# A change to a kernel

A Trainium2 kernel in raw Bass. Each change is traced through the code before it is run; then its result is given, and at the end why.

## The inputs

From the reference program:

~~~python
D_MODEL = 1024
BATCH = 1
SEQ = 256
DEPTH = 2
D_MIX = D_MODEL
POOL_WIDTH = D_MIX // 4
POOL_WINDOWS = (2, 4, 8, 16)
POOL_GROUP = POOL_WIDTH // len(POOL_WINDOWS)
QK_NOPE = 128
QK_ROPE = 64
V_HEAD = 128
ATTN_WIDTH = D_MIX - POOL_WIDTH
N_HEADS = ATTN_WIDTH // V_HEAD
Q_LORA = 384
KV_LORA = 256
IN_WIDTH = POOL_WIDTH + Q_LORA + KV_LORA + QK_ROPE
ROPE_THETA = 10000.0
Q_BLOCK = 128
N_EXPERTS = 64
TOP_K = 8
N_GROUPS = 8
TOPK_GROUPS = 4
D_EXPERT = D_MODEL // 4
ROUTED_SCALE = 2.5
DISPATCH_BLOCK = 256
DEEPNORM_ALPHA = (2.0 * DEPTH) ** 0.25
DEEPNORM_BETA = (8.0 * DEPTH) ** -0.25
LN_EPS = 1e-5
RMS_EPS = 1e-6
kernel_name = "hybrid_pool_mla_moe_deepnorm_adaln"
_drawn_inputs = setup_inputs
def setup_inputs(seed: int = 0) -> dict:
    key = jax.random.key(seed)
    ks = jax.random.split(key, 26)
    L, D, E, F = DEPTH, D_MODEL, N_EXPERTS, D_EXPERT
    def nrm(k, shape, scale):
        return jax.random.normal(k, shape, jnp.float32) * scale
    return {
        "x": nrm(ks[0], (BATCH, SEQ, D), 1.0),
        "c": nrm(ks[1], (BATCH, D), 1.0),
        "positions": (jnp.arange(SEQ, dtype=jnp.int32)[None, :]
                      + jax.random.randint(ks[2], (BATCH, 1), 0, 4096, dtype=jnp.int32)),
        "w_ada": nrm(ks[3], (L, D, 6 * D), D ** -0.5),
        "b_ada": nrm(ks[4], (L, 6 * D), 0.01),
        "w_in": nrm(ks[5], (L, D, IN_WIDTH), D ** -0.5),
        "q_norm_g": 1.0 + nrm(ks[6], (L, Q_LORA), 0.01),
        "kv_norm_g": 1.0 + nrm(ks[7], (L, KV_LORA), 0.01),
        "w_uq": nrm(ks[8], (L, Q_LORA, N_HEADS * (QK_NOPE + QK_ROPE)), Q_LORA ** -0.5),
        "w_ukv": nrm(ks[9], (L, KV_LORA, N_HEADS * (QK_NOPE + V_HEAD)), KV_LORA ** -0.5),
        "w_pool": nrm(ks[10], (L, len(POOL_WINDOWS), POOL_GROUP, POOL_GROUP), POOL_GROUP ** -0.5),
        "pool_scale": 1.0 + nrm(ks[11], (L, POOL_WIDTH), 0.1),
        "w_out": nrm(ks[12], (L, D_MIX, D), DEEPNORM_BETA * D_MIX ** -0.5),
        "ln1_g": 1.0 + nrm(ks[13], (L, D), 0.01),
        "ln1_b": nrm(ks[14], (L, D), 0.01),
        "w_router": nrm(ks[15], (L, D, E), D ** -0.5),
        "router_bias": nrm(ks[16], (L, E), 0.01),
        "w_exp_gate": nrm(ks[17], (L, E, D, F), D ** -0.5),
        "w_exp_up": nrm(ks[18], (L, E, D, F), D ** -0.5),
        "w_exp_down": nrm(ks[19], (L, E, F, D), DEEPNORM_BETA * F ** -0.5),
        "w_sh_gate": nrm(ks[20], (L, D, F), D ** -0.5),
        "w_sh_up": nrm(ks[21], (L, D, F), D ** -0.5),
        "w_sh_down": nrm(ks[22], (L, F, D), DEEPNORM_BETA * F ** -0.5),
        "ln2_g": 1.0 + nrm(ks[23], (L, D), 0.01),
        "ln2_b": nrm(ks[24], (L, D), 0.01),
    }
def setup_inputs(seed=0):
    import zlib
    import numpy as np
    out = dict(_drawn_inputs(seed))
    spreads = {}
    factors = {'q_norm_g': 7.072, 'kv_norm_g': 4.11}
    for name, (base, spread) in spreads.items():
        noise = np.random.default_rng([zlib.crc32(name.encode()), seed]).standard_normal(out[name].shape)
        drawn = base * np.exp(spread * noise) if base else spread * noise
        out[name] = __import__('jax').numpy.asarray(drawn.astype(out[name].dtype))
    for name, factor in factors.items():
        out[name] = (out[name] * factor).astype(out[name].dtype)
    return out
~~~

## The kernel

This version passes the check below. Parts that the changes do not touch are left out, as marked.

~~~python
from contextlib import ExitStack
import numpy as np
import concourse.bass as bass
# ... lines 4 to 9 stand in the diff
AX_X = mybir.AxisListType.X
NT = 2
T = NT * P
D = 1024
KT = D // P
L = 2
WINDOWS = (2, 4, 8, 16)
POOL = 256
QL, KVL, ROPE, NOPE, VH = 384, 256, 64, 128, 128
HALF = ROPE // 2
H = 6
INW = POOL + QL + KVL + ROPE
HW = INW // 2
QW = NOPE + ROPE
# ... lines 24 to 30 stand in the diff
ROUTED = 2.5
SCALE = float(QW) ** -0.5
# ... lines 33 to 54 stand in the diff
    c[:, C_ID:C_ID + P] = np.eye(P)
    causal = np.where(i[:, None] >= i[None, :], 0.0, NEG)
    c[:, C_MASK:C_MASK + P] = causal
# ... lines 58 to 67 stand in the diff
        inside = (t[:, None] <= t[None, :]) & (t[:, None] > t[None, :] - w)
        band[k] = inside / np.minimum(t + 1, w)[None, :] - np.eye(T)
    first = band[:, :P, :].transpose(1, 0, 2).reshape(P, -1)
    second = band[:, P:, P:].transpose(1, 0, 2).reshape(P, -1)
    return c, np.ascontiguousarray(np.concatenate([first, second], axis=1).astype(np.float32))
def decoder_trunk(nc, x, c, positions, w_ada, b_ada, w_in, q_norm_g, kv_norm_g, w_uq, w_ukv, w_pool,
                  pool_scale, w_out, ln1_g, ln1_b, w_router, router_bias, w_exp_gate, w_exp_up,
                  w_exp_down, w_sh_gate, w_sh_up, w_sh_down, ln2_g, ln2_b, consts_dram, band_dram, out):
    mod_dram = nc.dram_tensor("mod_rows", (L, 6 * D), F32, kind="Internal").ap()
    ds = bass.ds
    with ExitStack() as ctx:
        ctx.enter_context(nc.allow_non_contiguous_dma(reason="short vectors laid on partitions"))
        def sb(name, cols, dt=F32, rows=P):
            return ctx.enter_context(nc.sbuf_tensor(name, [rows, cols], dt))
        def sem(name):
# ... lines 83 to 89 stand in the diff
        rows = sb("rows", 5 * D)
        temp = sb("temp", 2 * D)
# ... lines 92 to 100 stand in the diff
        g_row, lng_row, lnb_row, sc_row, sh_row = (rows[:, i * D:(i + 1) * D] for i in range(5))
# ... lines 102 to 108 stand in the diff
        upper = const[:, C_UP:C_UP + P]
        ones = const[:, C_ONE:C_ONE + P]
        freq = const[:, C_FREQ:C_FREQ + HALF]
        def gate_w(s):
            return ring[:, s * SLOT_W:s * SLOT_W + KT * F].rearrange("p (k f) -> p k f", k=KT)
        def up_w(s):
            return ring[:, s * SLOT_W + KT * F:s * SLOT_W + 2 * KT * F].rearrange("p (k f) -> p k f", k=KT)
        def down_w(s):
            return ring[:, s * SLOT_W + 2 * KT * F:(s + 1) * SLOT_W].rearrange("p (k d) -> p k d", k=FT)
        def gate_up(s):
            return ring[:, s * SLOT_W:s * SLOT_W + 2 * KT * F].rearrange("p (q k f) -> p q k f", q=2, k=KT)
# ... lines 120 to 148 left out
        mt = [0]
        def moe(n):
            mt[0] += n
# ... lines 152 to 172 stand in the diff
        score = rt(0).rearrange("p (j e) -> p j e", j=NT)
        choice = rt(128).rearrange("p (j e) -> p j e", j=NT)
# ... lines 175 to 178 left out
        cmp2 = rt(640).rearrange("p (j a b) -> p j a b", j=NT, a=NG)
        masked = rt(768).rearrange("p (j e) -> p j e", j=NT)
# ... lines 181 to 190 stand in the diff
        eps_rms = small[:, 5:6]
        bn = small[:, 16:40].rearrange("p (j s) -> p j s", j=NT)
# ... lines 193 to 202 left out
        ubase = small[0:1, 108:109]
# ... lines 204 to 210 left out
        ps = ctx.enter_context(nc.psum_tensor("ps", [P, 8, 512], F32))
        acc3 = ps[:, 0:4, :].rearrange("p (j h) n -> p j h n", j=NT)
        B_F, B_T, B_0, B_1 = 4, 5, 6, 7
# ... lines 214 to 216 left out
        lat_ready krp_ready band_in tm_done tm_ready lat_done latT_ready krT_done krT_ready vec_in wpool_in pool_done
        pool_ready w2_in jobs_done jobsA_ready jobsD_ready qr_ready qrT_done qrT_ready scores_done s_ready
# ... lines 219 to 237 stand in the diff
                eng.sem_inc(s[n], B0)
            for n in twice.split():
                eng.sem_inc(s[n], 2 * B0)
            for one in ones:
                eng.sem_inc(one, 1)
        @block.sync
        def _(sp):
            sp.dma_start(c8, c.rearrange("b (k p) -> (b k) p", p=P)).then_inc(s["c_in"], 16)
            sp.dma_start(const[:, :], consts_dram).then_inc(s["consts_in"], 16)
            sp.dma_start(posi, positions.rearrange("b (j p) -> p (b j)", p=P)).then_inc(s["pos_in"], 16)
            sp.dma_start(x3, x.rearrange("b (j p) d -> p (b j) d", p=P)).then_inc(s["x_in"], 16)
            def ada_tiles(l, first, end):
                for t in range(first, end):
                    part, kt = divmod(t, KT)
                    sp.wait_ge(ada_used[t % ADA_BUFS], l * ADA_USES + t // ADA_BUFS + 1)
                    src = w_ada[ds(l, 1), kt * P:(kt + 1) * P, part * ADA_W:(part + 1) * ADA_W]
                    sp.dma_start(ada[t % ADA_BUFS], src.rearrange("a p (g n) -> p (a g) n", g=4)).then_inc(ada_landed[t % ADA_BUFS], 16)
            def ada_bias(l, part):
                src = b_ada[ds(l, 1), part * ADA_W:(part + 1) * ADA_W]
                for g in range(4):
                    sp.dma_start(mod_bias[part][32 * g:32 * g + 32, :],
                                 src[:, g * 512:(g + 1) * 512].to_broadcast([32, 512])).then_inc(s["bias_in"], 16)
            def store_mod(l, part):
                sp.wait_ge(s["mod_val_ready"], l * 3 + part + 1)
                dst = mod_dram[ds(l, 1), part * ADA_W:(part + 1) * ADA_W].rearrange("a (g n) -> (a g) n", g=4)
                sp.dma_start(dst, mod_val[part][0:P:32, :]).then_inc(s["mod_written"], 16)
# ... lines 264 to 283 stand in the diff
                sp.wait_ge(s["layer_ready"], l + 1)
                ada_bias(l, 1)
# ... lines 286 to 303 left out
                mod_row(g_row, 2, s["rows1_in"])
                ada_tiles(l, 20, 24)
# ... lines 306 to 329 stand in the diff
        @block.tensor
        def _(pe):
            mm = nc.tensor.matmul
            tr = nc.tensor.transpose
# ... lines 334 to 337 left out
            tr(ps[:, 4, 0:KT], c8, ident[0:KT, 0:KT]).then_inc(s["cT_done"], 1)
# ... lines 339 to 348 left out
            with pe.Fori(0, L) as l:
# ... lines 350 to 499 left out
                pe.wait_ge(s["sh_landed"], (l + 1) * 48)
# ... lines 501 to 505 left out
                last.then_inc(s["sh_up_done"], 1)
                pe.wait_ge(s["sel_ready"], l + 1)
# ... lines 508 to 515 stand in the diff
                        for half in range(2):
# ... lines 517 to 541 stand in the diff
                            pe.wait_ge(s["y1_ready"], b)
# ... lines 543 to 590 stand in the diff
            fn(sinv, ang, ACT.Sin)
            fn(cosv, red, ACT.Sin).then_inc(s["rope_ready"], 1)
            with act.Fori(0, L) as l:
# ... lines 594 to 616 left out
                for n in range(2, 12):
                    act.wait_ge(s["jobs_done"], l * 12 + n + 1)
                    b = ps[:, 2 + n % 6, :]
                    if n < 5:
                        dst, src = qT3[:, 2 * (n - 2):2 * (n - 2) + 2, :], b.rearrange("p (h t) -> p h t", h=2)
                    elif n < 8:
                        dst, src = kT3[:, 2 * (n - 5):2 * (n - 5) + 2, :], b.rearrange("p (h t) -> p h t", h=2)
# ... lines 624 to 648 left out
                def norm(which):
# ... lines 650 to 652 left out
                    for j in range(NT):
                        fn(t3[:, j, :], t3[:, j, :], ACT.Identity, scale=rstd[:, j:j + 1], bias=nmr[:, j:j + 1]).then_inc(s["ln_norm"], 1)
                norm(0)
                for b in range(4):
                    act.wait_ge(s["h2T_done"], l * 4 + b + 1)
                    fn(xT3[:, 2 * b:2 * b + 2, :], ps[:, 4 + b, :].rearrange("p (k t) -> p k t", k=2), ACT.Copy).then_inc(s["h2T_ready"], 1)
                act.wait_ge(s["logits_done"], l + 1)
                fn(score.rearrange("p j e -> p (j e)"), ps[:, 4, 0:NT * E], ACT.Exp, scale=-1.0).then_inc(s["esc_ready"], 1)
                act.wait_ge(s["sh_up_done"], l + 1)
                fn(shsil, ps[:, 5, :], ACT.Silu).then_inc(s["shsil_ready"], 1)
# ... lines 663 to 674 stand in the diff
                        act.wait_ge(s["mid_ready"], b)
# ... lines 676 to 732 stand in the diff
            for j in range(NT):
                ins = v.tensor_scalar(ang[:, j, :], freq, posf[:, j:j + 1], None, ALU.mult)
# ... lines 735 to 752 left out
            with dve.Fori(0, L) as l:
                def link(ins, own=False):
                    links[1] += 1
                    ins.then_inc(s["dve_link"], 1)
                    dve.wait_ge(s["dve_link"], l * DVE_LINKS + links[1])
                    if own:
                        passed(dve)
                def mod_value(part, plus_one):
                    dve.wait_ge(ada_used[(part * KT + KT - 1) % ADA_BUFS], l * ADA_USES + (part * KT + KT - 1) // ADA_BUFS + 2)
                    dve.wait_ge(s["bias_in"], (l * 3 + part + 1) * 64)
                    first = v.tensor_tensor(mod_val[part], ps[:, 7, :], mod_bias[part], ALU.add)
# ... lines 764 to 861 left out
                for k in range(NT * NG):
                    ins = v.max(t2[:, k, :], ch[:, k, :])
# ... lines 864 to 870 left out
                for j in range(NT):
                    ins = v.tensor_tensor(cmp2[:, j], cmp2[:, j], lower, ALU.mult)
# ... lines 873 to 882 left out
                for j in range(NT):
                    ins = v.max(top8[:, j, :], masked[:, j, :])
                link(ins, own=True)
                for j in range(NT):
                    ins = v.match_replace(sel[:, j, :], top8[:, j, :], masked[:, j, :], -3e38)
                link(ins)
                v.tensor_tensor(sel, sel, masked, ALU.not_equal).then_inc(s["sel_ready"], 1)
# ... lines 890 to 893 left out
                for j in range(NT):
                    v.tensor_scalar(G[:, j, :], G[:, j, :], grec[:, j:j + 1], ROUTED, ALU.mult, ALU.mult)
                dve.wait_ge(s["shsil_ready"], l + 1)
# ... lines 897 to 934 stand in the diff
                norm(1)
                link(v.tensor_copy(std, rstd))
            assert links[1] == DVE_LINKS, links
            dve.sem_inc(s["layer_ready"], 1)
# ... lines 939 to 955 left out
~~~

## The check

Each version is built for the chip and then run in the instruction-level simulator with its race detector on. The run must end, and the outputs must be finite and agree with the reference within bounds. A version can fail by a data race, a semaphore race, a deadlock, NaN or inf, wrong values, a read of memory that it has not written, or a refusal by the build. The simulator fills memory that was never written with NaN and refuses most reads of bytes that still belong to an earlier tile. The race detector takes semaphore waits and drains, with what follows from them, as order. Queue order serves between TensorE's matmuls and transposes, except in the row-tile case below; on another engine it does not order a compute instruction's write after an earlier compute instruction's read, whatever the distance. It also counts as data races, when nothing orders them, two engines on one PSUM bank and 32-partition quadrant, reads included; two matmuls from different row tiles of one tiling mode into one bank and quadrant; and two Pool instructions in which different Q7 cores both read or both write the same 16 partitions, the cores being counted from each operand's start partition. A wait on an engine's compute instruction covers its earlier compute instructions. Most reads of SBUF or PSUM bytes last written under another tensor's name are refused, padding included.

## Change 1, to the kernel above

~~~diff
--- before.py
+++ after.py
@@ -4,6 +4,7 @@
 from concourse import mybir
 P = 128
 F32 = mybir.dt.float32
+F32R = mybir.dt.float32r
 I32 = mybir.dt.int32
 ALU = mybir.AluOpType
 ACT = mybir.ActivationFunctionType
@@ -24,7 +25,11 @@
 E, NG, TOPG, TOPK = 64, 8, 4, 8
 F = 256
 FT = F // P
-UNIT = 64
+PAIR_UNIT = P // 2
+QUAD_UNIT = P // 4
+CYCLE = 8
+CYCLES = E // CYCLE
+ROUNDS = 3
 RING = 4
 ALPHA = (2.0 * L) ** 0.25
 LN_EPS, RMS_EPS = 1e-5, 1e-6
@@ -33,22 +38,29 @@
 NEG = -1e30
 ADA_W = 2048
 ADA_PARTS = 6 * D // ADA_W
-ADA_BUFS = 6
+ADA_BUFS = 4
 ADA_USES = ADA_PARTS * KT // ADA_BUFS
 TWO_PI_PARTS = (6.28125, 0.0019350051879882812, 3.0199159819567396e-07)
 MAGIC = 12582912.0
 SLOT_W = 3 * KT * F
 DVE_LINKS = 81
 B0 = 1
-MAXB = B0 + L * (E // 2) * (T // UNIT)
+MAXB = B0 + L * CYCLES * (2 * (T // PAIR_UNIT) + T // QUAD_UNIT)
 C_ID = 0
-C_MASK = C_ID + P
+C_GATE = C_ID + P
+C_MASK = C_GATE + NT * 4
 C_UP = C_MASK + 3 * P
 C_ONE = C_UP + P
 C_IOTA = C_ONE + P
-C_FREQ = C_IOTA + UNIT
+C_FREQ = C_IOTA + PAIR_UNIT
 C_LT = C_FREQ + HALF
-C_N = C_LT + NG * NG
+C_KEY = C_LT + NG * NG
+C_KEYC = C_KEY + E
+C_NUM = C_KEYC + 1
+C_ORDER = C_NUM + 1
+C_WEIGHT = C_ORDER + E
+C_STEP = C_WEIGHT + E
+C_N = C_STEP + T // QUAD_UNIT
 def shape_constants():
     c = np.zeros((P, C_N), np.float32)
     i = np.arange(P)
@@ -58,10 +70,27 @@
     c[:, C_MASK + 2 * P:C_MASK + 3 * P] = causal
     c[:, C_UP:C_UP + P] = i[:, None] < i[None, :]
     c[:, C_ONE:C_ONE + P] = 1.0
-    c[:, C_IOTA:C_IOTA + UNIT] = np.arange(UNIT)[None, :]
+    c[:, C_IOTA:C_IOTA + PAIR_UNIT] = np.arange(PAIR_UNIT)[None, :]
+    order = np.zeros((CYCLES, CYCLE), np.int64)
+    order[0, :4] = np.arange(4)
+    for k in range(1, CYCLES):
+        order[k, 0:2] = 2 + 2 * k + np.arange(2)
+        order[k, 2:4] = E // 2 - 2 * k + np.arange(2)
+    order[:, 4:] = E // 2 + np.arange(E // 2).reshape(CYCLES, 4)
+    assert sorted(order.ravel()) == list(range(E))
+    c[:, C_ORDER:C_ORDER + E] = order.reshape(1, E)
+    c[:, C_WEIGHT:C_WEIGHT + E] = np.tile([1.0] * 4 + [2.0] * 4, CYCLES)[None, :]
+    steps = np.arange(T // QUAD_UNIT) * PAIR_UNIT + 0.5
+    steps[0] = -1.0
+    c[:, C_STEP:C_STEP + T // QUAD_UNIT] = steps[None, :]
     c[:, C_FREQ:C_FREQ + HALF] = (10000.0 ** (-np.arange(HALF) / HALF)).astype(np.float32)[None, :]
     g = np.arange(NG)
-    c[:, C_LT:] = (g[None, :] < g[:, None]).astype(np.float32).reshape(1, -1)
+    e = np.arange(P)
+    key = (E - 1 - e) + np.where(e < RING, (RING - e) * 2.0 ** 20, 0.0)
+    c[:, C_KEY:C_KEY + E] = key[None, :E]
+    c[:, C_KEYC] = key
+    c[:, C_NUM] = e
+    c[:, C_LT:C_LT + NG * NG] = (g[None, :] < g[:, None]).astype(np.float32).reshape(1, -1)
     t = np.arange(T)
     band = np.zeros((len(WINDOWS), T, T), np.float32)
     for k, w in enumerate(WINDOWS):
@@ -83,7 +112,8 @@
             return ctx.enter_context(nc.semaphore(name))
         ring = sb("ring", RING * SLOT_W)
         w1 = sb("w1", KT * D)
-        w2 = sb("w2", 6912)
+        w2 = sb("w2", 4560)
+        scat = ctx.enter_context(nc.sbuf_tensor("scat", [P, T + 2 * D], F32R))
         router_sb = sb("router_sb", KT * E)
         x_sb = sb("x_sb", NT * D)
         xT = sb("xT", KT * T)
@@ -92,9 +122,10 @@
         const = sb("const", C_N)
         modl = sb("modl", 2 * KT)
         c32 = sb("c32", KT * 32)
-        small = sb("small", 160)
+        small = sb("small", 112)
         colv = sb("colv", 8)
-        btab = sb("btab", E // 2 + 1, I32, 1)
+        btab = sb("btab", CYCLES * ROUNDS + 1, I32, 1)
+        otab = sb("otab", E, I32, 1)
         x3 = x_sb[:, :].rearrange("p (j d) -> p j d", j=NT)
         xT3 = xT[:, :].rearrange("p (k t) -> p k t", k=KT)
         t3 = temp[:, :].rearrange("p (j d) -> p j d", j=NT)
@@ -102,7 +133,7 @@
         win3 = w1[:, 0:KT * INW].rearrange("p (k n) -> p k n", k=KT)
         wout3 = w1[:, :].rearrange("p (k n) -> p k n", k=KT)
         uq3 = w2[:, 0:3 * H * QW].rearrange("p (k n) -> p k n", k=3)
-        ukv3 = w2[:, 3456:3456 + 2 * H * 256].rearrange("p (k n) -> p k n", k=2)
+        ukv3 = ring[:, ADA_BUFS * ADA_W:ADA_BUFS * ADA_W + 2 * H * 256].rearrange("p (k n) -> p k n", k=2)
         router3 = router_sb[:, :].rearrange("p (k e) -> p k e", k=KT)
         ident = const[:, C_ID:C_ID + P]
         mask = const[:, C_MASK:C_MASK + 3 * P]
@@ -152,21 +183,23 @@
             return w2[:, mt[0] - n:mt[0]]
         h2p = moe(NT * D).rearrange("p (j d) -> p j d", j=NT)
         hTb = moe(KT * P).rearrange("p (k n) -> p k n", k=KT)
-        ysb = moe(D)
-        ST = moe(T)
-        S = moe(NT * P).rearrange("p (j g n) -> p j g n", j=NT, g=2)
-        SG = moe(NT * P).rearrange("p (j g n) -> p j g n", j=NT, g=2)
+        ST = scat[:, 0:T]
+        y_hi, y_lo = scat[:, T:T + D], scat[:, T + D:]
+        S = moe(NT * P).rearrange("p (j n) -> p j n", j=NT)
         sil = moe(F)
         mid = moe(F)
         midT = moe(FT * P).rearrange("p (k n) -> p k n", k=FT)
         R = moe(NT * E).rearrange("p (j e) -> p j e", j=NT)
         G = moe(NT * E).rearrange("p (j e) -> p j e", j=NT)
-        Rc = moe(NT * 2).rearrange("p (j g) -> p j g", j=NT)
-        Gc = moe(NT * 2).rearrange("p (j g) -> p j g", j=NT)
+        Rc = moe(NT * 4).rearrange("p (j g) -> p j g", j=NT)
+        Gc = const[:, C_GATE:C_GATE + NT * 4].rearrange("p (j g) -> p j g", j=NT)
+        TW = P + NT * 4
+        ident_gates = const[:, C_ID:C_ID + TW]
+        gslot = moe(1)
         sel = moe(NT * E).rearrange("p (j e) -> p j e", j=NT)
-        shmid = moe(FT * T).rearrange("p (k t) -> p k t", k=FT)
+        shmid = hTb[:, 0:4, :].rearrange("p k n -> p (k n)").rearrange("p (k t) -> p k t", k=FT)
         rbias = moe(E)
-        assert mt[0] <= 6912
+        assert mt[0] <= 4560
         shsil = temp[:, 1536:2048]
         def rt(i, n=NT * E):
             return temp[:, i:i + n]
@@ -181,10 +214,15 @@
         top8 = rt(896, NT * 8).rearrange("p (j e) -> p j e", j=NT)
         gsum = rt(912, NT)
         grec = rt(914, NT)
+        kabove = temp[0:1, 512:512 + E * (T // QUAD_UNIT)].rearrange("p (e k) -> p e k", e=E)
+        kweighted = temp[0:1, 1160:1160 + E]
         kcnt = temp[0:1, 1024:1024 + E]
-        kcum = temp[0:1, 1088:1088 + E]
-        kcnt2 = temp[0:1, 1160:1160 + E]
-        kmax = temp[0:1, 1224:1224 + E // 2]
+        kmax = temp[0:1, 1088:1088 + CYCLES * ROUNDS]
+        kcum = temp[0:1, 1112:1112 + CYCLES * ROUNDS]
+        key = rt(1260, E)
+        above = rt(1324, E)
+        place = rt(1388, E)
+        ecol = rt(1452, 3)
         posi = small[:, 0:2].bitcast(I32)
         posf = small[:, 2:4]
         eps_ln = small[:, 4:5]
@@ -219,19 +257,23 @@
         exp_ready probs_ready pT_done PT_ready pv_done pv_ready wout_in mix_done rows1_in rows2_in ln_stats
         ln_std ln_coef ln_norm h2_ready h2T_done h2T_ready router_in rbias_in logits_done esc_ready sh_up_done
         shsil_ready shmid_ready sel_ready rank_done table_ready rg_ready
-        sh_landed S_ready gath_done hT_ready gu_done sil_ready mid_ready SG_ready midT_done midT_ready down_done
-        ST_done ST_ready y0_ready y1_ready scat_done sh_free out_done ang_ready gc_ready rc_ready pro_link
+        sh_landed S_ready gath_done hT_ready gu_done sil_ready mid_ready midT_done midT_ready down_done
+        ST_done ST_ready y0_ready y1_ready scat_done sh_free out_done ang_ready hi_ready y_free count_ready key_ready place_ready order_done gc_ready rc_ready pro_link
         dve_link waits_passed dist_ready""".split()
         s = {n: sem(n) for n in names}
         ada_landed = [sem(f"ada_landed{i}") for i in range(ADA_BUFS)]
         ada_used = [sem(f"ada_used{i}") for i in range(ADA_BUFS)]
-        w_landed = [sem(f"w_landed{i}") for i in range(RING)]
-        w_free = [sem(f"w_free{i}") for i in range(RING)]
+        gu_landed = [sem(f"gu_landed{i}") for i in range(RING // 2)]
+        down_landed = [sem(f"down_landed{i}") for i in range(RING // 2)]
         def passed(eng):
             eng.sem_inc(s["waits_passed"], 1)
+        def btab_value(eng, r):
+            return eng.value_load(btab[0:1, ds(r, 1)], min_val=B0, max_val=MAXB)
         def blocks(eng, r):
-            begin = eng.value_load(btab[0:1, ds(r, 1)], min_val=B0, max_val=MAXB)
-            return begin, eng.value_load(btab[0:1, ds(r + 1, 1)], min_val=B0, max_val=MAXB)
+            begin = btab_value(eng, r)
+            return begin, btab_value(eng, r + 1)
+        def placed(eng, place):
+            return eng.value_load(otab[0:1, ds(place, 1)], min_val=0, max_val=E - 1)
         block = ctx.enter_context(nc.Block())
         def start_counts(eng, counts="", twice="", ones=()):
             for n in counts.split():
@@ -264,20 +306,28 @@
                 sp.wait_ge(s["mod_written"], (l * 2 + part) * 16)
             def lay(w, l):
                 return w[ds(l, 1)]
-            def expert(slot, l, e):
-                sp.dma_start(gate_w(slot), w_exp_gate[ds(l, 1), ds(e, 1)].rearrange("a b (p k) f -> p (a b k) f", k=KT)).then_inc(w_landed[slot], 16)
-                sp.dma_start(up_w(slot), w_exp_up[ds(l, 1), ds(e, 1)].rearrange("a b (p k) f -> p (a b k) f", k=KT)).then_inc(w_landed[slot], 16)
-                sp.dma_start(down_w(slot), w_exp_down[ds(l, 1), ds(e, 1)].rearrange("a b (k p) d -> p (a b k) d", p=P)).then_inc(w_landed[slot], 16)
+            def load_gate_up(l, q, experts):
+                for g, e in enumerate(experts):
+                    for dst, w in ((gate_w, w_exp_gate), (up_w, w_exp_up)):
+                        sp.dma_start(dst(2 * q + g), w[ds(l, 1), ds(e, 1)].rearrange("a b (p k) f -> p (a b k) f", k=KT)).then_inc(gu_landed[q], 16)
+            def load_down(l, q, experts):
+                for g, e in enumerate(experts):
+                    sp.dma_start(down_w(2 * q + g), w_exp_down[ds(l, 1), ds(e, 1)].rearrange("a b (k p) d -> p (a b k) d", p=P)).then_inc(down_landed[q], 16)
             def row(dst, src, sm_):
                 sp.dma_start(dst, src.to_broadcast([P, D])).then_inc(sm_, 16)
+            sp.wait_ge(s["table_ready"], 1)
             with sp.Fori(0, L) as l:
                 def mod_row(dst, m, sm_):
                     row(dst, mod_dram[ds(l, 1), m * D:(m + 1) * D], sm_)
                 sp.wait_ge(s["sh_free"], l + 1)
                 ada_bias(l, 0)
-                for k in range(2):
-                    sp.wait_ge(w_free[k], l * (E // RING) + 1)
-                ada_tiles(l, 0, 4)
+                used = btab_value(sp, CYCLES * ROUNDS)
+                sp.wait_ge(s["gu_done"], used)
+                passed(sp)
+                ada_tiles(l, 0, 2)
+                sp.wait_ge(s["down_done"], used * 2)
+                passed(sp)
+                ada_tiles(l, 2, 4)
                 sp.wait_ge(s["mix_done"], l + 1)
                 sp.dma_start(win3, lay(w_in, l).rearrange("a (k p) n -> p (a k) n", p=P)).then_inc(s["win_in"], 16)
                 ada_tiles(l, 4, 8)
@@ -306,24 +356,43 @@
                 store_mod(l, 2)
                 mod_row(sc_row, 4, s["rows1_in"])
                 mod_row(sh_row, 3, s["rows1_in"])
-                for k in range(2):
-                    expert(k, l, k)
+                sp.wait_ge(s["jobs_done"], (l + 1) * 12)
+                load_gate_up(l, 0, (0, 1))
+                load_down(l, 0, (0, 1))
                 sp.wait_ge(s["pv_ready"], (l + 1) * H)
                 sp.dma_start(gate_w(3), lay(w_sh_gate, l).rearrange("a (p k) f -> p (a k) f", k=KT)).then_inc(s["sh_landed"], 16)
                 sp.dma_start(up_w(3), lay(w_sh_up, l).rearrange("a (p k) f -> p (a k) f", k=KT)).then_inc(s["sh_landed"], 16)
                 sp.dma_start(down_w(3), lay(w_sh_down, l).rearrange("a (k p) d -> p (a k) d", p=P)).then_inc(s["sh_landed"], 16)
-                expert(2, l, 2)
+                sp.dma_start(gate_w(2), w_exp_gate[ds(l, 1), 2:3].rearrange("a b (p k) f -> p (a b k) f", k=KT)).then_inc(gu_landed[1], 16)
+                sp.dma_start(up_w(2), w_exp_up[ds(l, 1), 2:3].rearrange("a b (p k) f -> p (a b k) f", k=KT)).then_inc(gu_landed[1], 16)
+                sp.dma_start(down_w(2), w_exp_down[ds(l, 1), 2:3].rearrange("a b (k p) d -> p (a b k) d", p=P)).then_inc(down_landed[1], 16)
                 sp.wait_ge(s["h2_ready"], (l + 1) * NT)
                 sp.dma_start(rbias, lay(router_bias, l).to_broadcast([P, E])).then_inc(s["rbias_in"], 16)
                 mod_row(g_row, 5, s["rows2_in"])
                 row(lng_row, lay(ln2_g, l), s["rows2_in"])
                 row(lnb_row, lay(ln2_b, l), s["rows2_in"])
                 sp.wait_ge(s["sh_free"], l + 2)
-                expert(3, l, 3)
-                with sp.Fori(1, E // RING) as i:
-                    for k in range(RING):
-                        sp.wait_ge(w_free[k], l * (E // RING) + i + 1)
-                        expert(k, l, i * RING + k)
+                sp.dma_start(gate_w(3), w_exp_gate[ds(l, 1), 3:4].rearrange("a b (p k) f -> p (a b k) f", k=KT)).then_inc(gu_landed[1], 16)
+                sp.dma_start(up_w(3), w_exp_up[ds(l, 1), 3:4].rearrange("a b (p k) f -> p (a b k) f", k=KT)).then_inc(gu_landed[1], 16)
+                sp.dma_start(down_w(3), w_exp_down[ds(l, 1), 3:4].rearrange("a b (k p) d -> p (a b k) d", p=P)).then_inc(down_landed[1], 16)
+                sp.wait_ge(s["table_ready"], l + 2)
+                passed(sp)
+                def refill(l, q, used_round, place):
+                    used = btab_value(sp, used_round + 1)
+                    experts = [placed(sp, place + g) for g in range(2)]
+                    sp.wait_ge(s["gu_done"], used)
+                    passed(sp)
+                    load_gate_up(l, q, experts)
+                    sp.wait_ge(s["down_done"], used * 2)
+                    passed(sp)
+                    load_down(l, q, experts)
+                with sp.Fori(0, CYCLES - 1) as i:
+                    for q in range(2):
+                        refill(l, q, i * ROUNDS + q, i * CYCLE + 4 + 2 * q)
+                    for q in range(2):
+                        refill(l, q, i * ROUNDS + 2, i * CYCLE + CYCLE + 2 * q)
+                for q in range(2):
+                    refill(l, q, (CYCLES - 1) * ROUNDS + q, (CYCLES - 1) * CYCLE + 4 + 2 * q)
             sp.wait_ge(s["layer_ready"], L + 1)
             sp.dma_start(out.rearrange("b (j p) d -> p (b j) d", p=P), x3).then_inc(s["out_done"], 16)
             sp.wait_ge(s["out_done"], 16)
@@ -508,8 +577,11 @@
                 mm(ps[:, 7, 0:E], upper, sel[:, 0, :], start=True, stop=True)
                 mm(ps[:, 7, E:2 * E], ones, sel[:, 0, :], start=True, stop=False)
                 mm(ps[:, 7, E:2 * E], upper, sel[:, 1, :], start=False, stop=True)
-                mm(ps[0:1, 7, 2 * E:3 * E], ones[:, 0:1], sel[:, 0, :], start=True, stop=False)
-                mm(ps[0:1, 7, 2 * E:3 * E], ones[:, 0:1], sel[:, 1, :], start=False, stop=True).then_inc(s["rank_done"], 1)
+                for j in range(NT):
+                    mm(ps[0:E, 7, 2 * E:3 * E], ones[:, 0:E], sel[:, j, :], start=j == 0, stop=j == 1)
+                for j in range(NT):
+                    last = mm(ps[0:E, 7, 3 * E:3 * E + 1], sel[:, j, :], ones[:, 0:1], start=j == 0, stop=j == 1)
+                last.then_inc(s["rank_done"], 1)
                 pe.wait_ge(s["shmid_ready"], l + 1)
                 for f in range(FT):
                     for j in range(NT):
@@ -517,25 +589,39 @@
                             last = mm(acc3[:, j, half, :], shmid[:, f, j * P:(j + 1) * P],
                                       down_w(3)[:, f, half * 512:(half + 1) * 512], start=f == 0, stop=f == FT - 1)
                 last.then_inc(s["sh_free"], 1)
-                def gather(b, half):
-                    for kt in range(4 * half, 4 * half + 4):
+                def gather(b, half, quarters=(0, 1)):
+                    for kt in range(4 * half + 2 * quarters[0], 4 * half + 2 * quarters[-1] + 2):
                         for j in range(NT):
                             last = mm(ps[:, B_0 + half, (kt % 4) * P:(kt % 4 + 1) * P], h2p[:, j, kt * P:(kt + 1) * P],
-                                      S[:, j].rearrange("p g n -> p (g n)"), start=j == 0, stop=j == NT - 1)
-                    last.then_inc(s["gath_done"], 1)
-                pe.wait_ge(s["table_ready"], l + 1)
+                                      S[:, j, :], start=j == 0, stop=j == NT - 1)
+                    if quarters[-1] == 1:
+                        last.then_inc(s["gath_done"], 1)
+                pe.wait_ge(s["place_ready"], l + 1)
+                passed(pe)
+                mm(ps[0:1, 7, 4 * E:5 * E], ecol[0:E, 2:3], place[0:E, :], start=True, stop=True)
+                mm(ps[0:1, 7, 5 * E:6 * E], const[0:E, C_NUM:C_NUM + 1], place[0:E, :], start=True, stop=True).then_inc(s["order_done"], 1)
+                def turned(b):
+                    for j in range(NT):
+                        last = mm(ps[:, B_T, j * TW:(j + 1) * TW], S[:, j, :],
+                                  ident_gates, start=True, stop=True)
+                    last.then_inc(s["ST_done"], 1)
+                pe.wait_ge(s["table_ready"], l + 2)
                 pe.wait_ge(s["shmid_ready"], l + 1)
                 passed(pe)
                 b0 = pe.value_load(btab[0:1, 0:1], min_val=B0, max_val=MAXB)
                 pe.wait_ge(s["S_ready"], b0 + l + 1)
                 gather(b0, 0)
+                turned(b0)
                 gather(b0, 1)
-                with pe.Fori(0, E // RING) as i:
-                    for q in range(2):
-                        begin, end = blocks(pe, i * 2 + q)
-                        slots = (2 * q, 2 * q + 1)
-                        for k in slots:
-                            pe.wait_ge(w_landed[k], (l * (E // RING) + i + 1) * 48)
+                with pe.Fori(0, CYCLES) as i:
+                    end = btab_value(pe, i * ROUNDS)
+                    for rd, slots in enumerate(((0, 1), (2, 3), (0, 1, 2, 3))):
+                        begin, end = end, btab_value(pe, i * ROUNDS + rd + 1)
+                        unit = P // len(slots)
+                        halves = (rd,) if rd < 2 else (0, 1)
+                        loads = (l * CYCLES + i) * 2 + (1 if rd < 2 else 2)
+                        for q in halves:
+                            pe.wait_ge(gu_landed[q], loads * 64)
                         passed(pe)
                         with pe.Fori(begin, end) as b:
                             pe.wait_ge(s["hT_ready"], (b + l + 1) * 2)
@@ -543,48 +629,48 @@
                             passed(pe)
                             for kt in range(KT):
                                 for g, k in enumerate(slots):
-                                    last = mm(ps[64 * g:64 * g + 64, B_F, :].rearrange("p (q f) -> p q f", q=2),
-                                              hTb[:, kt, 64 * g:64 * g + 64], gate_up(k)[:, :, kt, :],
+                                    last = mm(ps[unit * g:unit * g + unit, B_F, :].rearrange("p (q f) -> p q f", q=2),
+                                              hTb[:, kt, unit * g:unit * g + unit], gate_up(k)[:, :, kt, :],
                                               start=kt == 0, stop=kt == KT - 1)
                             last.then_inc(s["gu_done"], 1)
                             pe.wait_ge(s["S_ready"], b + l + 2)
-                            pe.wait_ge(s["y0_ready"], b)
-                            gather(b + 1, 0)
+                            gather(b + 1, 0, (0,))
                             pe.wait_ge(s["mid_ready"], b + 1)
-                            pe.wait_ge(s["ST_ready"], b)
+                            pe.wait_ge(s["ST_ready"], b + l + 1)
                             for f in range(FT):
                                 last = tr(ps[:, B_T, f * P:(f + 1) * P], mid[:, f * P:(f + 1) * P], ident)
                             last.then_inc(s["midT_done"], 1)
-                            gather(b + 1, 1)
+                            gather(b + 1, 0, (1,))
                             def down(half, bank):
                                 for f in range(FT):
                                     for g, k in enumerate(slots):
-                                        last = mm(ps[64 * g:64 * g + 64, bank, :], midT[:, f, 64 * g:64 * g + 64],
+                                        last = mm(ps[unit * g:unit * g + unit, bank, :], midT[:, f, unit * g:unit * g + unit],
                                                   down_w(k)[:, f, half * 512:(half + 1) * 512], start=f == 0, stop=f == FT - 1)
                                 last.then_inc(s["down_done"], 1)
+                            for q in halves:
+                                pe.wait_ge(down_landed[q], loads * 32)
+                            passed(pe)
                             pe.wait_ge(s["midT_ready"], b + 1)
-                            pe.wait_ge(s["hT_ready"], (b + l + 1) * 2 + 1)
-                            passed(pe)
-                            down(0, B_0)
-                            pe.wait_ge(s["SG_ready"], b + 1)
-                            for j in range(NT):
-                                last = tr(ps[:, B_T, j * P:(j + 1) * P], SG[:, j].rearrange("p g n -> p (g n)"), ident)
-                            last.then_inc(s["ST_done"], 1)
+                            down(0, B_1)
+                            turned(b + 1)
                             down(1, B_F)
-                            pe.wait_ge(s["ST_ready"], b + 1)
+                            pe.wait_ge(s["y0_ready"], b + 1)
+                            gather(b + 1, 1)
                             for half in range(2):
-                                pe.wait_ge(s[f"y{half}_ready"], b + 1)
+                                if half == 1:
+                                    pe.wait_ge(s["y1_ready"], b + 1)
                                 for j in range(NT):
-                                    last = mm(acc3[:, j, half, :], ST[:, j * P:(j + 1) * P],
-                                              ysb[:, half * 512:(half + 1) * 512], start=False, stop=True,
-                                              skip_group_check=True)
+                                    for part in (y_hi, y_lo):
+                                        last = mm(acc3[:, j, half, :], ST[:, j * P:(j + 1) * P],
+                                                  part[:, half * 512:(half + 1) * 512], start=False, stop=True,
+                                                  skip_group_check=True)
                             last.then_inc(s["scat_done"], 1)
-                last = pe.value_load(btab[0:1, E // 2:E // 2 + 1], min_val=B0, max_val=MAXB)
+                last = btab_value(pe, CYCLES * ROUNDS)
                 pe.wait_ge(s["hT_ready"], (last + l + 1) * 2)
         @block.scalar
         def _(act):
             fn = nc.scalar.activation
-            start_counts(act, "sil_ready y0_ready", "hT_ready")
+            start_counts(act, "sil_ready", "hT_ready")
             act.wait_ge(s["cT_done"], 1)
             fn(c32v, ps[:, 4, 0:KT].unsqueeze(2).to_broadcast([P, KT, 32]), ACT.Silu).then_inc(s["c32_ready"], 1)
             act.wait_ge(s["ang_ready"], 1)
@@ -663,12 +749,12 @@
                 def gathered(b, half):
                     act.wait_ge(s["gath_done"], (b + l) * 2 + half + 1)
                     fn(hTb[:, 4 * half:4 * half + 4, :], ps[:, B_0 + half, :].rearrange("p (k n) -> p k n", k=4), ACT.Copy).then_inc(s["hT_ready"], 1)
-                act.wait_ge(s["table_ready"], l + 1)
+                act.wait_ge(s["table_ready"], l + 2)
                 passed(act)
                 b0 = act.value_load(btab[0:1, 0:1], min_val=B0, max_val=MAXB)
                 gathered(b0, 0)
                 gathered(b0, 1)
-                with act.Fori(0, E // 2) as r:
+                with act.Fori(0, CYCLES * ROUNDS) as r:
                     begin, end = blocks(act, r)
                     with act.Fori(begin, end) as b:
                         act.wait_ge(s["gu_done"], b + 1)
@@ -676,57 +762,60 @@
                         fn(sil, ps[:, B_F, 0:F], ACT.Silu).then_inc(s["sil_ready"], 1)
                         gathered(b + 1, 0)
                         gathered(b + 1, 1)
-                        act.wait_ge(s["down_done"], b * 2 + 1)
-                        act.wait_ge(s["scat_done"], b)
-                        fn(ysb[:, 0:512], ps[:, B_0, :], ACT.Copy).then_inc(s["y0_ready"], 1)
                 norm(1)
         @block.gpsimd
         def _(pool):
             eng = nc.gpsimd
-            start_counts(pool, "S_ready SG_ready rc_ready dist_ready")
+            start_counts(pool, "S_ready rc_ready dist_ready")
             eng.memset(eps_ln, LN_EPS)
             eng.memset(eps_rms, RMS_EPS).then_inc(s["eps_set"], 1)
-            iota = const[:, C_IOTA:C_IOTA + UNIT].unsqueeze(1).unsqueeze(1).to_broadcast([P, NT, 2, UNIT])
             pool.wait_ge(s["consts_in"], 16)
             with pool.Fori(0, L) as l:
-                def one_hot(count):
-                    eng.tensor_tensor(S, iota, Rc.unsqueeze(3).to_broadcast([P, NT, 2, UNIT]), ALU.subtract).then_inc(s["dist_ready"], 1)
+                def one_hot(count, n):
+                    shape = [P, NT, n, P // n]
+                    iota = const[:, C_IOTA:C_IOTA + P // n].unsqueeze(1).unsqueeze(1).to_broadcast(shape)
+                    eng.tensor_tensor(S.rearrange("p j (g n) -> p j g n", g=n), iota,
+                                      Rc[:, :, 0:n].unsqueeze(3).to_broadcast(shape), ALU.subtract).then_inc(s["dist_ready"], 1)
                     pool.wait_ge(s["dist_ready"], count)
                     passed(pool)
                     return eng.tensor_scalar(S, S, 0.0, None, ALU.is_equal)
-                pool.wait_ge(s["table_ready"], l + 1)
+                pool.wait_ge(s["table_ready"], l + 2)
                 passed(pool)
-                with pool.Fori(0, E // 2) as r:
-                    begin, end = blocks(pool, r)
-                    pool.wait_ge(s["SG_ready"], begin)
-                    pool.wait_ge(s["rc_ready"], l * (E // 2) + r + begin)
-                    passed(pool)
-                    eng.tensor_copy(Gc, G[:, :, ds(r * 2, 2)]).then_inc(s["gc_ready"], 1)
-                    eng.tensor_copy(Rc, R[:, :, ds(r * 2, 2)]).then_inc(s["rc_ready"], 1)
-                    pool.wait_ge(s["gc_ready"], l * (E // 2) + r + 1)
-                    passed(pool)
-                    with pool.Fori(begin, end) as b:
-                        pool.wait_ge(s["rc_ready"], l * (E // 2) + r + 1 + b)
-                        pool.wait_ge(s["gath_done"], (b + l) * 2)
-                        one_hot(b + l + 1).then_inc(s["S_ready"], 1)
-                        pool.wait_ge(s["S_ready"], b + l + 1)
-                        pool.wait_ge(s["ST_done"], b)
-                        eng.tensor_tensor(SG, S, Gc.unsqueeze(3).to_broadcast([P, NT, 2, UNIT]), ALU.mult).then_inc(s["SG_ready"], 1)
-                        eng.tensor_scalar(Rc, Rc, -float(UNIT), None, ALU.add).then_inc(s["rc_ready"], 1)
-                last = pool.value_load(btab[0:1, E // 2:E // 2 + 1], min_val=B0, max_val=MAXB)
-                pool.wait_ge(s["rc_ready"], (l + 1) * (E // 2) + last)
+                with pool.Fori(0, CYCLES) as i:
+                    end = btab_value(pool, i * ROUNDS)
+                    for rd in range(ROUNDS):
+                        begin, end = end, btab_value(pool, i * ROUNDS + rd + 1)
+                        copies = l * (CYCLES * ROUNDS) + i * ROUNDS + rd
+                        experts = [placed(pool, i * CYCLE + 2 * rd + g) for g in range(2 if rd < 2 else 4)]
+                        pool.wait_ge(s["ST_done"], begin + l)
+                        pool.wait_ge(s["rc_ready"], copies + begin)
+                        passed(pool)
+                        width = 4 // len(experts)
+                        for g, e in enumerate(experts):
+                            cols = slice(g * width, (g + 1) * width)
+                            eng.tensor_copy(Gc[:, :, cols], G[:, :, ds(e, 1)].to_broadcast([P, NT, width]))
+                            last = eng.tensor_copy(Rc[:, :, g:g + 1], R[:, :, ds(e, 1)])
+                        last.then_inc(s["rc_ready"], 1)
+                        with pool.Fori(begin, end) as b:
+                            pool.wait_ge(s["rc_ready"], copies + 1 + b)
+                            pool.wait_ge(s["gath_done"], (b + l) * 2)
+                            one_hot(b + l + 1, len(experts)).then_inc(s["S_ready"], 1)
+                            eng.tensor_scalar(Rc, Rc, -float(width * QUAD_UNIT), None, ALU.add).then_inc(s["rc_ready"], 1)
+                last = btab_value(pool, CYCLES * ROUNDS)
+                pool.wait_ge(s["rc_ready"], (l + 1) * (CYCLES * ROUNDS) + last)
                 pool.wait_ge(s["gath_done"], (last + l) * 2)
-                one_hot(last + l + 1).then_inc(s["S_ready"], 1)
+                one_hot(last + l + 1, 4).then_inc(s["S_ready"], 1)
         @block.vector
         def _(dve):
             v = nc.vector
             links = [0, 0]
-            start_counts(dve, "mid_ready midT_ready ST_ready y1_ready", ones=w_free)
+            start_counts(dve, "mid_ready midT_ready ST_ready y0_ready y1_ready", "hi_ready")
             def plink(ins):
                 links[0] += 1
                 ins.then_inc(s["pro_link"], 1)
                 dve.wait_ge(s["pro_link"], links[0])
             plink(v.memset(ubase, float(B0)))
+            v.tensor_copy(btab[0:1, CYCLES * ROUNDS:CYCLES * ROUNDS + 1], ubase).then_inc(s["table_ready"], 1)
             dve.wait_ge(s["pos_in"], 16)
             dve.wait_ge(s["consts_in"], 16)
             plink(v.tensor_copy(posf, posi))
@@ -897,38 +986,66 @@
                 v.tensor_tensor(shmid.rearrange("p k t -> p (k t)"), shsil, ps[:, 6, :], ALU.mult).then_inc(s["shmid_ready"], 1)
                 dve.wait_ge(s["rank_done"], l + 1)
                 rk = ps[:, 7, 0:NT * E].rearrange("p (j e) -> p j e", j=NT)
-                cnt = ps[0:1, 7, NT * E:NT * E + E]
-                link(v.scalar_tensor_tensor(R, rk, 1024.0, sel, ALU.add, ALU.mult))
+                v.scalar_tensor_tensor(R, rk, 1024.0, sel, ALU.add, ALU.mult)
+                v.tensor_copy(ecol[0:E, 2:3], ps[0:E, 7, 3 * E:3 * E + 1])
+                v.scalar_tensor_tensor(ecol[0:E, 0:1], ps[0:E, 7, 3 * E:3 * E + 1], float(E), const[0:E, C_KEYC:C_KEYC + 1], ALU.mult, ALU.add)
+                link(v.scalar_tensor_tensor(key[0:E, :], ps[0:E, 7, 2 * E:3 * E], float(E), const[0:E, C_KEY:C_KEY + E], ALU.mult, ALU.add))
+                link(v.tensor_scalar(above[0:E, :], key[0:E, :], ecol[0:E, 0:1], None, ALU.is_gt))
+                link(v.tensor_reduce(ecol[0:E, 1:2], above[0:E, :], AX_X, ALU.add))
+                v.tensor_scalar(place[0:E, :], const[0:E, C_ORDER:C_ORDER + E], ecol[0:E, 1:2], None, ALU.is_equal).then_inc(s["place_ready"], 1)
                 v.tensor_scalar(R, R, -1024.0, None, ALU.add)
-                link(v.tensor_scalar(kcnt, cnt, UNIT + 0.5, 1.0, ALU.is_gt, ALU.add))
-                for k in range(2, T // UNIT):
-                    link(v.tensor_scalar(kcnt2, cnt, k * UNIT + 0.5, None, ALU.is_gt))
-                    link(v.tensor_tensor(kcnt, kcnt, kcnt2, ALU.add))
-                link(v.tensor_reduce(kmax, kcnt.rearrange("p (r g) -> p r g", g=2), AX_X, ALU.max))
-                link(v.tensor_tensor_scan(kcum[:, 0:E // 2], ones[0:1, 0:E // 2], kmax, ubase, ALU.mult, ALU.add))
-                v.tensor_copy(btab[0:1, 1:E // 2 + 1], kcum[:, 0:E // 2])
+                dve.wait_ge(s["order_done"], l + 1)
+                cnt = ps[0:1, 7, 4 * E:5 * E]
+                v.tensor_copy(otab[0:1, :], ps[0:1, 7, 5 * E:6 * E])
+                link(v.tensor_tensor(kweighted, cnt, const[0:1, C_WEIGHT:C_WEIGHT + E], ALU.mult))
+                steps = T // QUAD_UNIT
+                link(v.tensor_tensor(kabove, kweighted.unsqueeze(2).to_broadcast([1, E, steps]),
+                                     const[0:1, C_STEP:C_STEP + steps].unsqueeze(1).to_broadcast([1, E, steps]), ALU.is_gt))
+                link(v.tensor_reduce(kcnt, kabove, AX_X, ALU.add))
+                k8 = kcnt.rearrange("p (c n) -> p c n", n=CYCLE)
+                km = kmax.rearrange("p (c r) -> p c r", r=ROUNDS)
+                for rd, (a, b) in enumerate(((0, 2), (2, 4), (4, 8))):
+                    ins = v.tensor_reduce(km[:, :, rd:rd + 1], k8[:, :, a:b].unsqueeze(2), AX_X, ALU.max)
+                link(ins)
+                link(v.tensor_tensor_scan(kcum, ones[0:1, 0:CYCLES * ROUNDS], kmax, ubase, ALU.mult, ALU.add))
+                v.tensor_copy(btab[0:1, 1:CYCLES * ROUNDS + 1], kcum)
                 link(v.tensor_copy(btab[0:1, 0:1], ubase))
-                v.tensor_copy(ubase, kcum[:, E // 2 - 1:E // 2]).then_inc(s["table_ready"], 1)
-                dve.wait_ge(s["table_ready"], l + 1)
+                v.tensor_copy(ubase, kcum[:, CYCLES * ROUNDS - 1:CYCLES * ROUNDS]).then_inc(s["table_ready"], 1)
+                dve.wait_ge(s["table_ready"], l + 2)
                 passed(dve)
-                with dve.Fori(0, E // RING) as i:
-                    for q in range(2):
-                        begin, end = blocks(dve, i * 2 + q)
-                        with dve.Fori(begin, end) as b:
-                            dve.wait_ge(s["sil_ready"], b + 1)
-                            dve.wait_ge(s["midT_done"], b)
-                            v.tensor_tensor(mid, sil, ps[:, B_F, F:2 * F], ALU.mult).then_inc(s["mid_ready"], 1)
-                            dve.wait_ge(s["midT_done"], b + 1)
-                            dve.wait_ge(s["down_done"], b * 2)
-                            v.tensor_copy(midT.rearrange("p k n -> p (k n)"), ps[:, B_T, 0:FT * P]).then_inc(s["midT_ready"], 1)
-                            dve.wait_ge(s["ST_done"], b + 1)
-                            dve.wait_ge(s["scat_done"], b)
-                            v.tensor_copy(ST, ps[:, B_T, 0:T]).then_inc(s["ST_ready"], 1)
-                            dve.wait_ge(s["down_done"], b * 2 + 2)
-                            v.tensor_copy(ysb[:, 512:D], ps[:, B_F, :]).then_inc(s["y1_ready"], 1)
-                        for k in (2 * q, 2 * q + 1):
-                            dve.sem_inc(w_free[k], 1)
-                total = dve.value_load(btab[0:1, E // 2:E // 2 + 1], min_val=B0, max_val=MAXB)
+                b0 = dve.value_load(btab[0:1, 0:1], min_val=B0, max_val=MAXB)
+                def turned(b):
+                    dve.wait_ge(s["ST_done"], b + l + 1)
+                    passed(dve)
+                    for g in range(4):
+                        q = slice(g * QUAD_UNIT, (g + 1) * QUAD_UNIT)
+                        v.tensor_scalar(gslot[q, :], ps[q, B_T, P + g:P + g + 1],
+                                        ps[q, B_T, TW + P + 4 + g:TW + P + 5 + g], None, ALU.add)
+                    return v.tensor_copy(ST.rearrange("p (j n) -> p j n", j=NT),
+                                         ps[:, B_T, 0:NT * TW].rearrange("p (j n) -> p j n", j=NT)[:, :, 0:P])
+                def parts(b, half, bank):
+                    hi, lo = (y[:, half * 512:(half + 1) * 512] for y in (y_hi, y_lo))
+                    dve.wait_ge(s["down_done"], b * 2 + half + 1)
+                    v.tensor_copy(hi, ps[:, bank, :]).then_inc(s["hi_ready"], 1)
+                    dve.wait_ge(s["hi_ready"], b * 2 + half + 1)
+                    return v.tensor_tensor(lo, ps[:, bank, :], hi.bitcast(F32), ALU.subtract)
+                turned(b0).then_inc(s["ST_ready"], 1)
+                with dve.Fori(0, CYCLES * ROUNDS) as r:
+                    begin, end = blocks(dve, r)
+                    with dve.Fori(begin, end) as b:
+                        dve.wait_ge(s["sil_ready"], b + 1)
+                        dve.wait_ge(s["midT_done"], b)
+                        dve.wait_ge(s["ST_ready"], b + l + 1)
+                        passed(dve)
+                        v.scalar_tensor_tensor(mid, ps[:, B_F, F:2 * F], gslot, sil, ALU.mult, ALU.mult).then_inc(s["mid_ready"], 1)
+                        dve.wait_ge(s["midT_done"], b + 1)
+                        dve.wait_ge(s["down_done"], b * 2)
+                        v.tensor_copy(midT.rearrange("p k n -> p (k n)"), ps[:, B_T, 0:FT * P]).then_inc(s["midT_ready"], 1)
+                        parts(b, 0, B_1).then_inc(s["y0_ready"], 1)
+                        parts(b, 1, B_F).then_inc(s["y1_ready"], 1)
+                        dve.wait_ge(s["scat_done"], b + 1)
+                        turned(b + 1).then_inc(s["ST_ready"], 1)
+                total = btab_value(dve, CYCLES * ROUNDS)
                 dve.wait_ge(s["scat_done"], total)
                 dve.wait_ge(s["hT_ready"], (total + l + 1) * 2)
                 dve.wait_ge(s["rows2_in"], (l + 1) * 48)
~~~

### Trace

1. Hunks in order.
- `F32R` added.
- `PAIR_UNIT`=64, `QUAD_UNIT`=32, 8 cycles of 3 rounds; `ADA_BUFS` 6→4; new `const` columns (`C_GATE`, keys, order, weights, steps).
- `w2` 6912→4560; new `scat` (F32R, 2304); `small` 112; `btab` 25; `otab` 64.
- `ukv3` leaves `w2[3456:6528]` for `ring[8192:11264]`.
- `moe` views: `ST`, `y_hi`, `y_lo` in `scat`; `Rc` 4 columns; `Gc` in `const`; `gslot`; `shmid` on `hTb`.
- `temp` views for sorting.
- Semaphores `gu_landed`, `down_landed`, `hi_ready`, `place_ready`, `order_done`; `w_free` removed.
- SP: refills gated by `gu_done`/`down_done`.
- PE: counts and order in bank 7, `turned` in bank 5, 32-wide column tiles, F32R scatter.
- ACT: `y0` copy removed.
- Pool: `SG` removed, per-expert copies.
- DVE: sort, tables, `turned`, `parts`.

2. SBUF space, in words. ring 24576, w1 8192, w2 4560, scat 2304, router 512, x_sb 2048, xT 2048, rows 5120, temp 2048 make 51408. `C_N` = 128+8+384+128+128+64+32+64+64+1+1+64+64+8 = 1138. modl 16, c32 256, small 112, colv 8, btab 25, otab 64 make 481. With `cs`, 128 words, the total is 53155 words = 212620 bytes, 680 above the passing version's 211940. The Trainium skill, "SBUF — State Buffer", gives about 208 KiB usable, 212992 bytes. It fits by a few hundred bytes before padding.

3. `moe` offsets in `w2`: h2p 0:2048, hTb :3072, S :3328, sil :3584, mid :3840, midT :4096, R :4224, G :4352, Rc 4352:4360, gslot :4361, sel :4489, rbias :4553. The assert holds.

4. `DVE_LINKS` = 81. The old block had 1+1+4+1+1+1 = 9 links. The new one links `key`, `above`, `ecol`, `kweighted`, `kabove`, `kcnt`, `ins`, the scan and `btab`: also 9, so the count agrees.

5. Operands. Quad rounds write PSUM from partitions 0, 32, 64, 96; the Trainium skill, "TensorE: Matmul & The Clock Gate", lists those four column positions. In `turned`, the DVE takes one PSUM tensor and one PSUM pointer scalar, and pointer scalars do not count against the one-input limit. `2*TW` = 272 ≤ 512. On F32R as a DVE output the Trainium skill does not say; both scatter operands are F32R tensors written under that type.

6. Bank 7 during sorting. The count groups run one after another, each opened by `start=True`. The order matmuls follow `place_ready`, raised by a DVE instruction after the reads of `rk` and the counts. The DVE reads columns 256:384 behind `order_done`; `gather(b0, 1)` follows `table_ready` ≥ l+2. `kabove` overlays `masked` and `grec`, whose reads precede three `link` waits. No overlap remains.

7. Sort values. `key` = 64·count + (63−e) + up to 4·2^20, exact in fp32 and distinct, so experts 0..3 take ranks 0..3 and match the fixed first loads. Steps are −1, 64.5, 128.5, …; weight 1 gives ⌈count/64⌉ blocks, weight 2 gives ⌈count/32⌉, never fewer than 1. SP refill places `i*8+4+2q` equal Pool's `i*8+4+g` for rd=2.

8. SP against PE. One load is 4 DMAs = 64 on `gu_landed[q]` and 2 DMAs = 32 on `down_landed[q]`. At l=0, i=0 PE needs 64 (rd 0, 1), then 128 (rd 2); at l=1, i=7 it needs 32·64, and SP issues 1+14+1 = 16 loads per q per layer. A refill follows `gu_done` ≥ `used`, so no second load fills a pending count. Experts 0, 1 overwrite `ukv3` only after `jobs_done` ≥ (l+1)·12. The `ukv3` load, the `ada` views and PE's `start_counts` are left out; the kept waits imply `ST_done` 1, `gath_done` 2, `down_done` 2.

9. PE block loop, l=0, b=1.
- Bank 5: `turned(1)` raises `ST_done` to 2; the DVE copy raises `ST_ready` to 2; the transposes need b+l+1 = 2. `turned(2)` follows `midT_ready` ≥ 2.
- Bank 6: `gather(2, 0)` follows `hT_ready` ≥ 4.
- Bank 7: `down(0, B_1)` follows the same wait; `gather(2, 1)` follows `y0_ready` ≥ 2.
- Bank 4: `down(1, B_F)` follows `mid_ready` ≥ 2; the next gate/up follows `y1_ready` ≥ b.
- `hi_ready` starts at 2 and reaches 3, 4 as required.
At l=1 the extra `turned(last)` and gather pair supply the `+ l` terms.

10. Removed ACT waits (`down_done`, `scat_done`). `parts(b)` overwrites `y_hi`, `y_lo` after the previous trip's `scat_done` ≥ b. `ST` is rewritten behind `scat_done` ≥ b+1. `gslot` is rewritten after `midT_done` ≥ b+1, which follows the `mid` instruction that read it. `shmid` is overwritten by ACT behind `gath_done`, later on PE than the shared down matmuls. Each is covered.

11. Pool, `Gc` and `S`. `Gc` is rewritten after `ST_done` ≥ begin+l, that is `turned(begin−1)`; `turned(begin)` follows `S_ready`, which covers the copies. `S` is rewritten after `gath_done` ≥ (b+l)·2, and `turned` precedes that second gather on PE. `rc_ready` goes 1→2 at the copy and the first trip needs 0+1+1 = 2. The gate pick `P+g` and `TW+P+4+g` selects `Gc[0,g]` and `Gc[1,g]`, duplicated by `width`=2 for pairs.

12. Pool, `Rc`: who writes all 8 words before the first read? At l=0, i=0, rd=0, `experts` has two entries, so `eng.tensor_copy(Rc[:, :, g:g + 1], ...)` writes g=0, 1: words 4352, 4353, 4356, 4357. `one_hot` reads `Rc[:, :, 0:n]` with n=2, which is written. The next line, `eng.tensor_scalar(Rc, Rc, -float(width * QUAD_UNIT), None, ALU.add)`, reads all four columns, including 4354, 4355, 4358, 4359. Columns 2, 3 get their first copy at rd=2. Earlier writers of `w2`: `uq3` covers 0:3456 only. `ukv3` covered 3456:6528 in the passing version, and this diff moves it to `ring`. Lines 120 to 148 are left out; no printed line writes those words. Every round has at least one block (step 7), so trip b=1 executes this read on every schedule. The resulting NaN is overwritten at rd=2 before any `one_hot` with n=4, so it would not reach the output; the fault is the read itself.

13. Weighing. The waits and counts close in steps 6 to 11. A build refusal (a few hundred bytes of margin, F32R outputs, registers) would come first but is only possible, and no printed line forces it. The read of unwritten `Rc` columns is certain on the printed lines and comes in the first expert block of layer 0. It could be reported as a NaN on the way, or go unflagged. The forecast is a stop at that read of never-written memory.

Verdict before the run: it reads memory that it has not written, or goes out of bounds (chance of passing: 30 in 100).

### Result

The version read memory that it had not written, or went out of bounds.

~~~text
RuntimeError: Attempt to read data for sbuf tensor w2 (id: 8) accessed memory that's partially uninitialized
~~~

## Trying a fix

Step 12 found it: `w2` in the message holds `Rc`, and "partially uninitialized" fits columns 0, 1 written and 2, 3 unwritten. The decrement must cover only the columns that the round copied. Every four-expert round copies all four itself, so a memset would be superfluous.

~~~diff
--- before.py
+++ after.py
@@ -801,5 +801,6 @@
                             pool.wait_ge(s["gath_done"], (b + l) * 2)
                             one_hot(b + l + 1, len(experts)).then_inc(s["S_ready"], 1)
-                            eng.tensor_scalar(Rc, Rc, -float(width * QUAD_UNIT), None, ALU.add).then_inc(s["rc_ready"], 1)
+                            eng.tensor_scalar(Rc[:, :, 0:len(experts)], Rc[:, :, 0:len(experts)],
+                                              -float(width * QUAD_UNIT), None, ALU.add).then_inc(s["rc_ready"], 1)
                 last = btab_value(pool, CYCLES * ROUNDS)
                 pool.wait_ge(s["rc_ready"], (l + 1) * (CYCLES * ROUNDS) + last)
~~~

Pair rounds now read and write only columns 0 and 1 of `Rc`, which `one_hot` with n=2 uses. The closing `one_hot` with n=4 follows a round that wrote all four. No semaphore count, link count or space total changes. The risk is a second fault hidden behind the first expert block, in the F32R scatter, the table reuse or the layer boundary; the waits printed there close, so a pass is more likely than not. Chance of passing: 80 in 100.

The patched version passed the check.

The run confirms that the decrement of the unfilled `Rc` columns was the fault, and that no second one stood behind it in the check; the patched version was not run on a chip. The patch cures it: the read is gone, and no wait, count or part of the change is given up. By the code, filling all of `Rc` once before the first round, with a wait between that fill and the copies, would also serve; that was not run.

## Why change 1 failed

The check gives the rule: a version can fail by a read of memory that it has not written, even where, as here, no `one_hot` uses what comes of that read. Before the change `Rc` had two columns, and `eng.tensor_copy(Rc, R[:, :, ds(r * 2, 2)])` filled both ahead of the decrement.

By the code only the checker objects: `one_hot` reads `Rc[:, :, 0:n]`, and the rd=2 copies come before any call with n=4 (chip not run).

The trace in hindsight. The forecast was right, and step 12 decided it with the correct words and cause. Step 6 miscounts: "precede three `link` waits"; four links (`key`, `above`, `ecol`, `kweighted`) stand before the write of `kabove`, and the order still holds. Step 8 is loose in saying that experts 0 and 1 overwrite `ukv3`: slot 0 ends at word 6144 of `ring`, so only expert 1, in slot 1, does; the wait covers both. Step 8 inferred PE's start counts, whose lines are left out, from the kept waits, and step 12 assumed that no left-out line writes the unfilled words; the pass of the patched version, which changes that instruction alone, bears out step 12. The results settle step 13's doubts: the build accepted the space and the F32R outputs, and the read was flagged as uninitialized, not as NaN.

To carry over. When a buffer is widened for the largest case of a loop and smaller cases fill only part of it, check every whole-buffer operand, in-place updates included, against what the first and smallest case has written.
